# A change to a kernel

A Trainium2 kernel in raw Bass. Each change is traced through the code before it is run; then its result is given, and at the end why.

## The inputs

From the reference program:

~~~python
D_MODEL = 1024
BATCH = 1
SEQ = 1024
DEPTH = 2
DEC_BATCH = 8
DEC_SEQ = 16
PAST_LEN = 128
CHUNK = 64
Q_BLOCK = 128
N_MIXERS = 2
N_MLA = (DEPTH + 1) // 2
N_SB = DEPTH // 2
MLA_HEADS = 8
MLA_NOPE = 128
MLA_ROPE = 64
MLA_V = 128
MLA_Q_LORA = 512
MLA_KV_LORA = 256
MLA_IN = MLA_Q_LORA + MLA_KV_LORA + MLA_ROPE
ROPE_THETA = 10000.0
SB_HEADS = 16
SB_HEAD_DIM = 64
SB_WIDTH = SB_HEADS * SB_HEAD_DIM
D_FF = 4 * D_MODEL
EPS = 1e-6
kernel_name = 'hybrid_mla_stickbreaking_streaming_step'
_drawn_inputs = setup_inputs
def setup_inputs(seed: int = 0) -> dict:
    key = jax.random.key(seed)
    ks = jax.random.split(key, 24)
    f32 = jnp.float32
    def w(k, shape, fan_in):
        return jax.random.normal(k, shape, f32) * (fan_in ** -0.5)
    def gain(k, shape):
        return 1.0 + 0.1 * jax.random.normal(k, shape, f32)
    return {
        'x_prompt': jax.random.normal(ks[0], (BATCH, SEQ, D_MODEL), f32),
        'x_sample': jax.random.normal(ks[1], (DEC_BATCH, DEC_SEQ, D_MODEL), f32),
        'cache_mla_ckv': jax.random.normal(ks[2], (N_MLA, DEC_BATCH, PAST_LEN, MLA_KV_LORA), f32),
        'cache_mla_krope': jax.random.normal(ks[3], (N_MLA, DEC_BATCH, PAST_LEN, MLA_ROPE), f32),
        'cache_sb_k': jax.random.normal(ks[4], (N_SB, DEC_BATCH, PAST_LEN, SB_HEADS, SB_HEAD_DIM), f32),
        'cache_sb_v': jax.random.normal(ks[5], (N_SB, DEC_BATCH, PAST_LEN, SB_HEADS, SB_HEAD_DIM), f32),
        'norm_mix': gain(ks[6], (DEPTH, D_MODEL)),
        'norm_mlp': gain(ks[7], (DEPTH, D_MODEL)),
        'norm_final': gain(ks[8], (D_MODEL,)),
        'mla_w_in': w(ks[9], (N_MLA, D_MODEL, MLA_IN), D_MODEL),
        'mla_g_q': gain(ks[10], (N_MLA, MLA_Q_LORA)),
        'mla_w_qb': w(ks[11], (N_MLA, MLA_Q_LORA, MLA_HEADS * (MLA_NOPE + MLA_ROPE)), MLA_Q_LORA),
        'mla_g_kv': gain(ks[12], (N_MLA, MLA_KV_LORA)),
        'mla_w_kvb': w(ks[13], (N_MLA, MLA_KV_LORA, MLA_HEADS * (MLA_NOPE + MLA_V)), MLA_KV_LORA),
        'mla_w_o': w(ks[14], (N_MLA, MLA_HEADS * MLA_V, D_MODEL), MLA_HEADS * MLA_V),
        'sb_w_in': w(ks[15], (N_SB, D_MODEL, 3 * SB_WIDTH), D_MODEL),
        'sb_w_o': w(ks[16], (N_SB, SB_WIDTH, D_MODEL), SB_WIDTH),
        'mlp_w_up': w(ks[17], (DEPTH, D_MODEL, D_FF), D_MODEL),
        'mlp_w_down': w(ks[18], (DEPTH, D_FF, D_MODEL), D_FF),
    }
def setup_inputs(seed=0):
    import zlib
    import numpy as np
    out = dict(_drawn_inputs(seed))
    spreads = {}
    factors = {'mla_g_q': 3.319}
    for name, (base, spread) in spreads.items():
        noise = np.random.default_rng([zlib.crc32(name.encode()), seed]).standard_normal(out[name].shape)
        drawn = base * np.exp(spread * noise) if base else spread * noise
        out[name] = __import__('jax').numpy.asarray(drawn.astype(out[name].dtype))
    for name, factor in factors.items():
        out[name] = (out[name] * factor).astype(out[name].dtype)
    return out
~~~

## The kernel

This version passes the check below. Parts that the changes do not touch are left out, as marked.

~~~python
from contextlib import ExitStack
import numpy as np
import concourse.bass as bass
from concourse import mybir
F32 = mybir.dt.float32
F32R = mybir.dt.float32r
BF16 = mybir.dt.bfloat16
ACT = mybir.ActivationFunctionType
ALU = mybir.AluOpType
AX = mybir.AxisListType
P = 128
D_MODEL = 1024
KT = D_MODEL // P
SEQ = 1024
DEC_BATCH, DEC_SEQ, PAST = 8, 16, 128
NPT = SEQ // P
NT = NPT + 1
TOK = NT * P
HEADS, NOPE, ROPE, VDIM = 8, 128, 64, 128
Q_LORA, KV_LORA = 512, 256
QT, CT = Q_LORA // P, KV_LORA // P
MLA_IN = Q_LORA + KV_LORA + ROPE
SB_HEADS, SB_DIM = 16, 64
# ... lines 24 to 27 left out
MLA_SCALE = float((NOPE + ROPE) ** -0.5)
SB_SCALE = float(SB_DIM ** -0.5)
# ... lines 30 to 35 stand in the diff
    return ap.bitcast(F32)
def product(pe, out, w, m, start, stop, resumed=False):
# ... lines 38 to 42 left out
class Signal:
    def __init__(self, nc, name, credit=0):
        self.sem, self.credit = nc.alloc_semaphore(name), credit
    def start(self, engine):
        engine.sem_inc(self.sem, self.credit)
# ... lines 48 to 53 stand in the diff
        x_in = [sb(f"a_x{u}", [P, D_MODEL]) for u in range(2)]
        square_junk = sb("a_junk", [P, D_MODEL])
        xn = sb("a_xn", [P, D_MODEL])
        gain_x = sb("a_gain_x", [P, D_MODEL])
        gain_q = sb("a_gain_q", [P, Q_LORA])
        gain_kv = sb("a_gain_kv", [P, KV_LORA])
        cos_t = sb("a_cos", [P, NT, ROPE])
        sin_t = sb("a_sin", [P, NT, ROPE])
        h_t = [[sb(f"a_h{u}{s}", [P, KT, P], F32R) for s in "hl"] for u in range(2)]
# ... lines 63 to 74 left out
        qr = sb("a_qr", [P, HEADS * 2 * ROPE])
        qr_cos = sb("a_qrc", [P, HEADS * ROPE])
        qr_sin = sb("a_qrs", [P, HEADS * ROPE])
        qr_stack = [sb(f"a_qrst{u}", [P, HEADS, P], F32R) for u in range(2)]
# ... lines 79 to 82 left out
        bank = ctx.enter_context(nc.psum_tensor("a_ps", [P, 8, 512], F32))
        xt, a1, a2, cqt, ckt, qrp, qrt = (bank[:, 0:2, :], bank[:, 2, :], bank[:, 3, :], bank[:, 4, :],
                                          bank[:, 5, :], bank[:, 6, :], bank[:, 7, :])
# ... lines 86 to 99 stand in the diff
                 [(w_qr_raw[:, k, :], *(w[:, k, :] for w in w_qr)) for k in range(QT)]
        w_lo = [s["a_w_lo_pool"], s["a_w_lo_dve"]]
# ... lines 102 to 106 left out
        def _(sp):
            def load_x(t):
                if t >= 2:
                    sp.wait_ge(s["a_xn"], t - 1)
                sp.dma_start(x_in[t % 2][:], x_rows[t]).then_inc(s[f"a_x{t % 2}"], 16)
            def load_w(n):
                if n < KT:
                    dst, src = pieces[n][0], io["mla_w_in"][0, n * P:(n + 1) * P, :]
                else:
                    k = n - KT
                    src = io["mla_w_qb"][0, k * P:(k + 1) * P, :].rearrange(
                        "p (h c) -> p h c", h=HEADS)[:, :, NOPE:]
                    dst = pieces[n][0].rearrange("p (h c) -> p h c", h=HEADS)
                sp.dma_start(dst, src).then_inc(w_arrived[n], 16)
# ... lines 121 to 128 left out
            for dst, src in (
# ... lines 130 to 134 left out
                sp.dma_start(dst, src).then_inc(s["a_const"], 16)
            for n in range(KT, NW):
                load_w(n)
            def store(t):
# ... lines 139 to 145 left out
                sp.dma_start(k_out, kr[t % 2][:, 0:ROPE]).then_inc(s[f"a_st{t % 2}"], 16)
            def store_q(t):
                sp.wait_ge(s["a_qrt_lo"], 2 * (t + 1))
# ... lines 149 to 162 left out
            sp.wait_ge(s["a_next_w"], 48)
        @block.scalar
        def _(act):
# ... lines 166 to 178 left out
            def latents_hi(t):
                act.wait_ge(s["a_cqt"], t + 1)
                act.copy(cqT[0][:, :, t * P:(t + 1) * P],
                         cqt.rearrange("p (k c) -> p k c", k=QT)).then_inc(s["a_cq_hi"], 1)
# ... lines 183 to 186 left out
            def q_rope_hi(t, b):
# ... lines 188 to 190 left out
                act.copy(qr_stack[t % 2][:, 4 * b:4 * b + 4, :], rotary_bank(t, b).rearrange(
                    "p (k c) -> p k c", k=4)).then_inc(s["a_qrt_hi"], 1)
            def weights_hi(n):
                act.wait_ge(w_arrived[n], 16)
                raw, hi, _ = pieces[n]
                act.copy(hi, raw).then_inc(s["a_w_hi"], 1)
# ... lines 197 to 205 left out
            for t in range(NT):
# ... lines 207 to 221 left out
                act.wait_ge(s["a_cq_sq"], t + 1)
                act.activation(square_junk[:, 0:KV_LORA], a2[:, 0:KV_LORA], ACT.Square,
# ... lines 224 to 229 stand in the diff
                    q_rope_hi(t, b)
        @block.gpsimd
        def _(pool):
# ... lines 233 to 241 left out
            def weights_rest(n):
                pool.wait_ge(s["a_w_hi"], n + 1)
                raw, hi, lo = pieces[n]
                pool.tensor_tensor(lo, raw, f32(hi), ALU.subtract).then_inc(w_lo[0], 1)
# ... lines 246 to 257 left out
        def _(dve):
            def normalise_x(t):
# ... lines 260 to 262 left out
                dve.scalar_tensor_tensor(out=xn[:], in0=x_in[t % 2][:], scalar=rs[:, t, 0:1],
                                         in1=gain_x[:], op0=ALU.mult, op1=ALU.mult).then_inc(s["a_xn"], 1)
            def h_lo(t):
                for b in range(2):
                    dve.wait_ge(s["a_h_hi"], 2 * t + b + 1)
                    dst = [h_t[t % 2][i][:, 4 * b:4 * b + 4, :] for i in range(2)]
                    dve.tensor_tensor(dst[1], xt[:, b, :].rearrange("p (k c) -> p k c", k=4),
                                      f32(dst[0]), ALU.subtract).then_inc(s["a_h_lo"], 1)
            def latents_lo(t):
                cols = slice(t * P, (t + 1) * P)
                dve.wait_ge(s["a_cq_hi"], t + 1)
                dve.tensor_tensor(cqT[1][:, :, cols], cqt.rearrange("p (k c) -> p k c", k=QT),
                                  f32(cqT[0][:, :, cols]), ALU.subtract).then_inc(s["a_cq_lo"], 1)
                dve.wait_ge(s["a_ck_hi"], 2 * (t + 1))
                dve.tensor_tensor(ckvT[1][:, :, cols], ckt[:, 0:CT * P].rearrange("p (k c) -> p k c", k=CT),
                                  f32(ckvT[0][:, :, cols]), ALU.subtract).then_inc(s["a_ck_lo"], 1)
                dve.tensor_tensor(krT[1][:, cols], ckt[:, CT * P:CT * P + P],
                                  f32(krT[0][:, cols]), ALU.subtract).then_inc(s["a_ck_lo"], 1)
            def rotate(out, parts, src, heads, t, mul_sem, done_sem, waits):
# ... lines 282 to 290 left out
                twice = [x.rearrange("p (h o c) -> p h o c", h=heads, o=1).broadcast_to(
# ... lines 292 to 294 left out
            def q_rope_lo(t, b):
                dve.wait_ge(s["a_qrt_hi"], 2 * t + b + 1)
                low = qr_stack[t % 2][ROPE:P, 4 * b:4 * b + 4, :]
                dve.tensor_tensor(low, rotary_bank(t, b)[ROPE:P, :].rearrange("p (k c) -> p k c", k=4),
                                  f32(low), ALU.subtract).then_inc(s["a_qrt_lo"], 1)
            def weights_rest(n):
                dve.wait_ge(s["a_w_hi"], n + 1)
                raw, hi, lo = pieces[n]
                dve.tensor_tensor(lo, raw, f32(hi), ALU.subtract).then_inc(w_lo[1], 1)
# ... lines 304 to 312 left out
            def rotate_queries(t):
                waits = [("a_qr", t + 1)]
                if t >= 1:
                    waits += [("a_qrot", t), ("a_qrt", 2 * t)]
                rotate(qr[:], (qr_cos[:], qr_sin[:]), queries_bank(t), HEADS, t, "a_qr_mul", "a_qrot", waits)
            for t in range(NT):
# ... lines 319 to 335 left out
                dve.scalar_tensor_tensor(out=ckv[t % 2][:], in0=a2[:, 0:KV_LORA],
                                         scalar=rs[:, t, 2:3], in1=gain_kv[:],
                                         op0=ALU.mult, op1=ALU.mult).then_inc(s["a_ckv"], 1)
                waits = [("a_kr", t)] if t >= 1 else []
                rotate(kr[t % 2][:], (kr_cos[:], kr_sin[:]), a2[:, KV_LORA:KV_LORA + ROPE], 1, t,
# ... lines 341 to 354 stand in the diff
                pe.wait_ge(s["a_xn"], t + 1)
                for b in range(2):
                    if t >= 1:
                        pe.wait_ge(s["a_h_lo"], 2 * (t - 1) + b + 1)
                    for k in range(4):
                        last = pe.transpose(xt[:, b, k * P:(k + 1) * P],
                                            xn[:, (4 * b + k) * P:(4 * b + k + 1) * P], ident[:])
                    last.then_inc(s["a_xt"], 1)
# ... lines 363 to 382 left out
            def transpose_rotary(t, b):
                pe.wait_ge(s["a_qrot"], t + 1)
                if rotary_bank(t, b) is qrt and 2 * t + b >= 1:
                    pe.wait_ge(s["a_qrt_lo"], 2 * t + b - (t == NT - 1))
                for k in range(4):
                    h = 4 * b + k
                    last = pe.transpose(rotary_bank(t, b)[:, k * P:(k + 1) * P], qr[:, h * P:(h + 1) * P], ident[:])
                last.then_inc(s["a_qrt"], 1)
            def project(t, out, c0, c1, done, emptied):
# ... lines 392 to 394 left out
                for k in range(KT):
                    if t == 0:
                        pe.wait_ge(w_lo[k % 2], k // 2 + 1)
                    last = product(pe, out[:, 0:c1 - c0], [h[:, k, :] for h in h_t[t % 2]],
                                   [w[:, k, c0:c1] for w in w_in], k == 0, k == KT - 1)
                last.then_inc(s[done], 1)
# ... lines 401 to 409 stand in the diff
                    transpose_latents(t - 1)
                project(t, a2, Q_LORA, MLA_IN, "a_a2", [("a_kr", t)] if t else [])
                if t >= 2:
                    transpose_rotary(t - 2, 1)
                if t == 1:
                    for w in w_lo:
                        pe.wait_ge(w, NW // 2)
# ... lines 417 to 427 stand in the diff
    first = P if keys == 640 else 0
    chunks, at = [], first
# ... lines 430 to 432 left out
        at = end
# ... lines 434 to 443 left out
def raw_weights(nc, ctx):
    return [ctx.enter_context(nc.sbuf_tensor(f"raw_{n}", shape, F32)) for n, shape in (
        ("wq", [P, QT, 2, NOPE]), ("wkv", [P, CT, 2, NOPE + VDIM]))]
def load_raw_weights(sp, io, raw, i, wq_in, wkv_in):
    for a in range(2):
        sp.dma_start(raw[0][:, :, a, :], io["mla_w_qb"][0].rearrange(
# ... lines 450 to 456 stand in the diff
    QK = Q_TASKS + K_TASKS
    WEIGHTS_AT = 6
    TAIL = {13: (0, 1), 14: (2, 3), 15: (4, 5, 6, 7), 16: (8, 9)}
    with nc.cleanup_on_exit(), ExitStack() as ctx:
        def sb(name, shape, dt=F32):
            return ctx.enter_context(nc.sbuf_tensor(name, shape, dt))
        wq_raw, wkv_raw = raw
        wq = [sb(f"b_wq{s}", [P, QT, 2, NOPE], F32R) for s in "hl"]
        wkv = [sb(f"b_wkv{s}", [P, CT, 2, NOPE + VDIM], F32R) for s in "hl"]
        qn = [sb(f"b_qn{s}", [P, 2, TOK], F32R) for s in "hl"]
        kn = [sb(f"b_kn{s}", [P, 2, SEQ], F32R) for s in "hl"]
        v = [sb(f"b_v{s}", [P, NPT, 2 * VDIM], F32R) for s in "hl"]
        qr = sb("b_qr", [P, 2, SEQ], F32R)
        prob = [sb(f"b_p{u}", [P, SEQ]) for u in range(3)]
        pt = [[sb(f"b_pt{u}{s}", [P, NPT, GQ], F32R) for s in "hl"] for u in range(2)]
# ... lines 472 to 474 left out
        w_four = sb("b_w_four", [P, CT, 4, NOPE + VDIM])
        w_two = raw[0][:].rearrange("p k a c -> p (k a c)").rearrange("p (k n) -> p k n", k=CT)
        bank = ctx.enter_context(nc.psum_tensor("b_ps", [P, 8, 512], F32))
        score = [bank[:, 2 * u:2 * u + 2, :].rearrange("p b c -> p (b c)") for u in range(2)]
        cqT, ckvT, krT, ident = io["cqT"], io["ckvT"], io["krT"], io["ident"]
        def signal(name, credit=0):
            return Signal(nc, name, credit)
        wq_in, wkv_in, qr_in = signal("b_wq_in"), signal("b_wkv_in"), signal("b_qr_in")
        w_hi, w_lo = signal("b_w_hi"), signal("b_w_lo")
        proj = signal("b_proj", 1)
# ... lines 485 to 504 left out
        def _(sp):
            def load_weights(i):
                load_raw_weights(sp, io, raw, i, wq_in.sem, wkv_in.sem)
            def load_rotary(i):
                sp.dma_start(f32(qr[:]), scratch["qr"][bass.ds(2 * i, 2), :, 0:SEQ].rearrange(
                    "h p c -> p h c")).then_inc(qr_in.sem, 16)
            def store(i, g):
                o_done.wait(sp, i * GROUPS + g + 1)
                cols = slice((g % 4) * GQ, (g % 4 + 1) * GQ)
                sp.dma_start(scratch["oT"][2 * i + g // 4, :, cols], o_st[g % 2][:]).then_inc(
                    o_out[g % 2].sem, 16)
            for x in o_out:
                x.start(sp)
            sp.sem_inc(wq_in.sem, 32)
            sp.sem_inc(wkv_in.sem, 16)
            sp.wait_ge(q_rope_out[0].sem, 16 * ((NT + 1) // 2))
            sp.wait_ge(q_rope_out[1].sem, 16 * (NT // 2))
            load_rotary(0)
            w_lo.wait(sp, 2)
            load_weights(1)
            def body(i, more_weights, more_pairs):
                for g in range(GROUPS - 1):
                    store(i, g)
                if more_weights:
                    w_lo.wait(sp, 2 * (i + 2))
                    load_weights(i + 2)
                if more_pairs:
# ... lines 532 to 537 stand in the diff
                sp.dma_start(w_four[:].rearrange("p k h c -> p k (h c)"), rows[:, :, 0:four]).then_inc(
                    smp_w_in.sem, 16)
                w_lo.wait(sp, 2 * PAIRS)
                sp.dma_start(w_two, rows[:, :, four:four + 2 * (NOPE + VDIM)]).then_inc(smp_w_in.sem, 16)
            with sp.Fori(0, PAIRS - 2) as i:
# ... lines 543 to 548 stand in the diff
        def _(act):
            exp_done.start(act)
            o_done.start(act)
            def project_hi(i, n):
                proj.wait(act, PROJ * i + n + 1)
                ps = project_bank(n)
                if n < Q_TASKS:
# ... lines 556 to 559 left out
                elif n < Q_TASKS + K_TASKS:
                    a, c = (n - Q_TASKS) // 2, (n - Q_TASKS) % 2
                    act.copy(kn[0][:, a, c * 512:(c + 1) * 512], ps).then_inc(proj_hi.sem, 1)
                else:
                    t = 2 * (n - Q_TASKS - K_TASKS)
                    act.copy(v[0][:, t:t + 2, :], ps.rearrange("p (t c) -> p t c", t=2)).then_inc(
                        proj_hi.sem, 1)
# ... lines 567 to 572 stand in the diff
                def exponential(n):
                    first, _, used = score_columns(n % NPT)
# ... lines 575 to 590 left out
                def output(g):
                    pv_done.wait(act, GROUPS * i + g + 1)
                    o_out[g % 2].wait(act, 16 * (GROUPS // 2 * i + g // 2))
# ... lines 594 to 599 left out
                for n in range(STEPS):
# ... lines 601 to 609 left out
                    for m in TAIL.get(n, ()) if not last else ():
                        project_hi(i + 1, m)
# ... lines 612 to 618 stand in the diff
        @block.vector
        def _(dve):
# ... lines 621 to 626 stand in the diff
            def project_lo(i, n):
                proj_hi.wait(dve, PROJ * i + n + 1)
                if n < Q_TASKS and n % 3 == 2:
                    q_smp_done.wait(dve, 2 * i + n // 3 + 1)
                ps = project_bank(n)
                if n < Q_TASKS:
                    a, c = n // 3, n % 3
                    out, hi, src = (*(x[:, a, c * 384:(c + 1) * 384] for x in qn[::-1]), ps[:, 0:384])
                elif n < Q_TASKS + K_TASKS:
                    a, c = (n - Q_TASKS) // 2, (n - Q_TASKS) % 2
                    out, hi, src = (*(x[:, a, c * 512:(c + 1) * 512] for x in kn[::-1]), ps)
                else:
                    t = 2 * (n - Q_TASKS - K_TASKS)
                    out, hi, src = (*(x[:, t:t + 2, :] for x in v[::-1]),
                                    ps.rearrange("p (t c) -> p t c", t=2))
                dve.tensor_tensor(out, src, f32(hi), ALU.subtract).then_inc(proj_lo.sem, 1)
# ... lines 643 to 648 stand in the diff
                def maximum(n):
                    first, _, used = score_columns(n % NPT)
# ... lines 651 to 664 left out
                def transposed_lo(n):
                    g, at = n // 2, (n % 2) * P
                    for j, task in enumerate(transpose_tasks(n)):
# ... lines 668 to 671 left out
                        dve.tensor_tensor(lo, task_bank(m)[:, 0:len(task) * P].rearrange(
                            "p (s c) -> p s c", c=P), f32(hi), ALU.subtract).then_inc(t_lo.sem, 1)
# ... lines 674 to 680 left out
                for n in range(STEPS):
# ... lines 682 to 685 left out
                    if n == WEIGHTS_AT and not last:
                        weights_lo(i + 1)
                    transposed_lo(n)
                    for m in TAIL.get(n, ()) if not last else ():
# ... lines 690 to 696 stand in the diff
        @block.tensor
        def _(pe):
            proj.start(pe)
            pv_done.start(pe)
            def project(i, n, first=False):
                if n < 4 and not first:
                    exp_done.wait(pe, STEPS * i + n // 2 - 1)
                elif n >= 4:
                    reused = n - 4 if n < QK - 2 else n - 3 if n >= QK + 1 else None
                    if reused is not None:
                        proj_lo.wait(pe, PROJ * i + reused + 1)
# ... lines 708 to 727 left out
                last.then_inc(proj.sem, 1)
            def body(i, is_last):
# ... lines 730 to 764 left out
                proj_lo.wait(pe, PROJ * i + QK - 3)
                qr_in.wait(pe, 16 * (i + 1))
                scores(0)
                proj_lo.wait(pe, PROJ * i + QK - 2)
# ... lines 769 to 772 left out
                for n in range(STEPS):
                    if n + 3 < STEPS:
                        scores(n + 3)
                    if n == 0:
                        proj_lo.wait(pe, PROJ * (i + 1))
# ... lines 778 to 783 left out
                    if n == min(TAIL) and not is_last:
                        w_lo.wait(pe, 2 * (i + 2))
                    for m in TAIL.get(n, ()) if not is_last else ():
                        project(i + 1, m)
# ... lines 788 to 810 stand in the diff
            hi = sb(f"c_wo{u}h", [P, D_MODEL], F32R)
            with nc.sbuf_tensor(f"c_wo{u}r", [P, D_MODEL], F32) as part:
# ... lines 813 to 819 stand in the diff
        pT.append(sb("c_pT1", [P, 2, P]))
        stat = sb("c_stat", [P, DEC_BATCH, 4])
        sb("c_pad", [P, 608])
        o_all = sb("c_o", [P, HEADS, P])
        latent = wkT[:].rearrange("p h k c -> p k h c")
        w_two = raw[0][:].rearrange("p k a c -> p (k a c)").rearrange("p (k n) -> p k n", k=CT)
        def w_kvb(k, h):
            if h < 4:
                return w_four[:, k, h, :]
            if h < 6:
                return w_two[:, k, (h - 4) * (NOPE + VDIM):(h - 3) * (NOPE + VDIM)]
            return raw[1][:, k, h - 6, :]
# ... lines 832 to 838 stand in the diff
        recip, normed, t_done, t_out = (signal(f"c_{n}") for n in ("rc", "nd", "t", "to"))
        pv_done, lat_out, o_done, o_out = (signal(f"c_{n}") for n in ("pv", "lo", "o", "oo"))
        w_o_in = [signal(f"c_wo_in{u}") for u in range(KT)]
        w_o_hi, w_o_lo = signal("c_wo_hi"), signal("c_wo_lo")
# ... lines 843 to 855 stand in the diff
            for u in range(KT):
                sp.dma_start(w_o_raw[u][:], w_o[u * P:(u + 1) * P, :]).then_inc(w_o_in[u].sem, 16)
            o_out.wait(sp, 2)
            sp.dma_start(scratch["oT"][:, :, SMP].rearrange("h p c -> p h c"), o_all[:]).then_inc(
                stored.sem, 16)
        @block.scalar
        def _(act):
# ... lines 863 to 866 left out
            for j in range(4):
                qa_done.wait(act, j + 1)
                act.copy(qa[:, j // 2, :, 4 * (j % 2):4 * (j % 2) + 4, :],
                         bank[:, 4 + j, :].rearrange("p (h b q) -> p b h q", h=4, b=DEC_BATCH)).then_inc(
# ... lines 871 to 883 left out
            def latents(b):
                pv_done.wait(act, b + 1)
                act.copy(latent[:, :, :, b * DEC_SEQ:(b + 1) * DEC_SEQ],
                         bank[:, 6 + b % 2, 0:CT * P].rearrange("p (k h q) -> p k h q", k=CT, h=HEADS)).then_inc(
# ... lines 888 to 891 left out
            for b in range(DEC_BATCH):
# ... lines 893 to 902 left out
                act.copy(pT[b % 2][0:DEC_SEQ, 1, :], bank[0:DEC_SEQ, 4 + b % 2, P:2 * P]).then_inc(
# ... lines 904 to 907 left out
            for j in range(2):
                o_done.wait(act, j + 1)
                act.copy(o_all[:, 4 * j:4 * j + 4, :], bank[:, 4 + j, :].rearrange(
                    "p (h c) -> p h c", h=4)).then_inc(o_out.sem, 1)
        @block.gpsimd
        def _(pool):
            for u in range(KT):
                w_o_hi.wait(pool, u + 1)
                hi, lo = w_o_split[u]
                pool.tensor_tensor(lo[:], w_o_raw[u][:], f32(hi[:]), ALU.subtract).then_inc(w_o_lo.sem, 1)
# ... lines 918 to 949 left out
        def _(pe):
# ... lines 951 to 964 left out
            def keys(b):
# ... lines 966 to 969 left out
                pe.transpose(bank[:, b % 2, CT * P:(CT + 1) * P],
                             cache_r[:, b, :, :].rearrange("p i c -> p (i c)"), ident[:]).then_inc(kt_done.sem, 1)
# ... lines 972 to 988 left out
            def values(b):
# ... lines 990 to 992 left out
                for k in range(CT):
                    out = bank[:, 6 + b % 2, k * P:(k + 1) * P]
                    pe.matmul(out, cache_c[:, b, k * P:(k + 1) * P], pT[b % 2][:, 0, :], start=True, stop=False)
# ... lines 996 to 1008 stand in the diff
                if b >= 1:
                    values(b - 1)
                if b + 2 < DEC_BATCH:
                    scores(b + 2)
                transposes(b)
            values(DEC_BATCH - 1)
            lat_out.wait(pe, DEC_BATCH)
            t_out.wait(pe, 2 * DEC_BATCH)
            for j in range(2):
                for c in range(4):
                    h = 4 * j + c
                    for k in range(CT):
                        last = pe.matmul(bank[:, 4 + j, c * P:(c + 1) * P], w_kvb(k, h)[:, NOPE:],
                                         latent[:, k, h, :], start=k == 0, stop=k == CT - 1)
# ... lines 1023 to 1029 stand in the diff
                 ("P7", "S3", "T3"), ("P3", "S4", "B22"), ("P4", "A22", "T4"))
TOKEN_OPERANDS = tuple(a for _, a, _ in DOWN_PRODUCTS)
WEIGHT_OPERANDS = tuple(b for _, _, b in DOWN_PRODUCTS) + ("B12",)
HALF_TOK = SEQ // 2
QUARTER = NPT // 2
def tokens_split(nc, ctx, name):
    hi = ctx.enter_context(nc.sbuf_tensor(f"{name}_h", [P, KT, TOK], F32R))
# ... lines 1037 to 1039 left out
def output_and_mlp_stage(nc, io, scratch, layer, w_o, loaded, made, load_x, tokens, next_gain, prompt_out, sample_out):
# ... lines 1041 to 1043 left out
    X_PIECES = ((0, 2), (2, 4), (4, 6), (6, 8))
# ... lines 1045 to 1051 left out
    with nc.cleanup_on_exit(), ExitStack() as ctx:
        def place(n, shape, at, dt=F32):
# ... lines 1054 to 1058 left out
        def signal(n, credit=0):
            return Signal(nc, f"{name}_{n}", credit)
# ... lines 1061 to 1096 left out
        token_shape, shape = [P, 2, 2 * P], [P, 2, HALF_TOK]
# ... lines 1098 to 1120 left out
        bank = ctx.enter_context(nc.psum_tensor(f"{name}_ps", [P, 8, 512], F32))
# ... lines 1122 to 1125 left out
        w_hi, w_lo = signal("whi"), [signal("wlo_pool"), signal("wlo_dve")]
# ... lines 1127 to 1226 left out
        def _(sp):
            def load_w_o(k):
                sp.dma_start(w_o_raw[k], w_o[k * P:(k + 1) * P, :]).then_inc(w_in[k].sem, 16)
            def load_outputs(g):
                a, b = O_PIECES[g]
                stored = 16 * (SB_HEADS // 2) + 16
# ... lines 1233 to 1251 left out
            def load_rows(n):
                tiles = slice(*X_PIECES[n])
# ... lines 1254 to 1343 left out
            def reload_x(i):
                tiles = (slice(0, 2), slice(2, 4), slice(4, 6), slice(6, 8), slice(8, 9))[i]
# ... lines 1346 to 1404 left out
        def _(act):
# ... lines 1406 to 1459 left out
            def keep_part(p, i):
                src = up_banks(p)[0]
# ... lines 1462 to 1710 left out
        def _(dve):
# ... lines 1712 to 1793 left out
            def join(p, i):
                alpha, beta, delta, _ = up_banks(p)
                src, kept_part, out, ready, freed = (
# ... lines 1797 to 1802 left out
            def activate(p, i):
                slot, src = ((0, z[0]), (1, z[1]), (2, relu), (3, z[0]))[i]
# ... lines 1805 to 2228 left out
    k = [ctx.enter_context(nc.sbuf_tensor(f"{name}_k{s}", [P, 2, SEQ], F32R)) for s in "hl"]
# ... lines 2230 to 2246 left out
def sb_input_stage(nc, io, scratch, h_t, sample, ahead, last_rows):
# ... lines 2248 to 2250 left out
    PAIRS_W = WIDTH // P
    COLS = TOK // 3
# ... lines 2253 to 2275 left out
    with nc.cleanup_on_exit(), ExitStack() as ctx:
        def sb(name, shape, dt=F32, stack=ctx):
            return stack.enter_context(nc.sbuf_tensor(name, shape, dt))
        def signal(name, credit=0):
            return Signal(nc, name, credit)
# ... lines 2281 to 2292 left out
        half_st = [[sb(f"d_half{u}{s}", [P, WIDTH], F32R) for s in "hl"] for u in range(3)]
        bank = ctx.enter_context(nc.psum_tensor("d_ps", [P, 8, 512], F32))
        w_in = [signal(f"d_w_in{u}") for u in range(2 * PIECES)]
        w_hi, w_lo = signal("d_w_hi"), [signal("d_wlo_dve"), signal("d_wlo_pool")]
# ... lines 2297 to 2317 left out
        def _(sp):
# ... lines 2319 to 2332 left out
            def store_halves(n):
                kind, g, t = TASKS[n]
                for s in range(2):
                    src = f32(half_st[n % 3][s][:])
                    if kind == "q":
                        dst = scratch["sb_q"][PAIRS_W * g + t // 3, s, :, (t % 3) * COLS:(t % 3 + 1) * COLS]
                        src = src[:, 0:COLS]
                    else:
                        a = PAIRS_W * (g - 2)
                        dst = scratch["sb_k"][a:a + PAIRS_W, s, :, t * P:(t + 1) * P].rearrange("h p c -> p h c")
                        src = src.rearrange("p (h c) -> p h c", h=PAIRS_W)
# ... lines 2344 to 2371 left out
        def _(act):
            def weights_hi(piece):
                if piece >= len(ahead):
                    w_in[piece % (2 * PIECES)].wait(act, 16 * loads(piece))
                act.copy(w[piece % (2 * PIECES)][1][:], raw_piece(piece)).then_inc(w_hi.sem, 1)
# ... lines 2377 to 2471 left out
class SbSchedule:
    PAIRS = SB_HEADS // 2
# ... lines 2474 to 2538 left out
def sb_attention_stage(nc, io, scratch, first_pair, sample, w_o, rows_in, o_out, smp_stored):
# ... lines 2540 to 2543 left out
    HALF = S.PAIRS // 2
    ROWS = 2 * DEC_SEQ
    SMP = slice(SEQ, TOK)
    with nc.cleanup_on_exit(), ExitStack() as ctx:
        def sb(name, shape, dt=F32):
            return ctx.enter_context(nc.sbuf_tensor(name, shape, dt))
        def signal(name, credit=0):
            return Signal(nc, name, credit)
# ... lines 2552 to 2575 left out
        bank = ctx.enter_context(nc.psum_tensor("e_ps", [P, 8, 512], F32))
# ... lines 2577 to 2794 left out
        def _(pool):
            weighted.start(pool)
            weighted_s.start(pool)
            def queries(i, f):
                b, half = batch(i, f), slice(f % 2 * HALF, (f % 2 + 1) * HALF)
                shape = [P, HALF, 2, DEC_SEQ]
# ... lines 2801 to 3010 left out
def build(nc, io):
    with nc.cleanup_on_exit(), ExitStack() as ctx:
        def sb(name, shape, dt=F32):
            return ctx.enter_context(nc.sbuf_tensor(name, shape, dt))
# ... lines 3015 to 3018 left out
        scratch = {
            "qr": nc.dram_tensor("scratch_qr", (HEADS, P, TOK), F32, kind="Internal").ap(),
            "oT": nc.dram_tensor("scratch_oT", (KT, P, TOK), F32, kind="Internal").ap(),
        }
        for name, shape in (("sb_q", (SB_HEADS // 2, 2, P, TOK)), ("sb_k", (SB_HEADS // 2, 2, P, SEQ))):
            scratch[name] = nc.dram_tensor(f"scratch_{name}", shape, F32, kind="Internal").ap()
        for name, shape in (("x", (NT, P, D_MODEL)), ("u", (7, PAIRS_FF, P, HALF_TOK)),
                            ("us", (2, PAIRS_FF, P, 2, P))):
            scratch[name] = nc.dram_tensor(f"scratch_{name}", shape, F32, kind="Internal").ap()
        q_rope_out = [Signal(nc, f"st_qr{u}") for u in range(2)]
        mla_out = [Signal(nc, f"st_mla{u}", 16) for u in range(2)]
        mla_smp_out, sb_rows_out = Signal(nc, "st_mla_smp"), Signal(nc, "st_sb_rows")
        sb_out, sb_smp_out = [Signal(nc, f"st_sb{u}", 16) for u in range(4)], Signal(nc, "st_sb_smp")
        with ExitStack() as mla:
            io["cqT"] = [mla.enter_context(nc.sbuf_tensor(f"cqT{s}", [P, QT, TOK], F32R)) for s in "hl"]
            io["ckvT"] = [mla.enter_context(nc.sbuf_tensor(f"ckvT{s}", [P, CT, TOK], F32R)) for s in "hl"]
            io["krT"] = [mla.enter_context(nc.sbuf_tensor(f"krT{s}", [P, TOK], F32R)) for s in "hl"]
# ... lines 3036 to 3043 stand in the diff
            tokens = tokens_split(nc, first, "h0")
            ahead = output_and_mlp_stage(nc, io, scratch, 0, io["mla_w_o"][0], [], w_o_made, True, tokens,
                                         io["norm_mix"][1:2, :], [], mla_smp_out)
            with ExitStack() as heads:
                sample = sample_rows(nc, heads, "d")
                first_pair = sb_input_stage(nc, io, scratch, tokens[1], sample, ahead, sb_rows_out)
        w_o_loaded = sb_attention_stage(nc, io, scratch, first_pair, sample, io["sb_w_o"][0], sb_rows_out, sb_out,
# ... lines 3051 to 3086 left out
    arrays, io = {}, {}
# ... lines 3088 to 3092 left out
    for name, shape in _OUTS:
        io[name] = nc.dram_tensor(name, shape, F32, kind="ExternalOutput").ap()
# ... lines 3095 to 3097 left out
~~~

## The check

Each version is built for the chip and then run in the instruction-level simulator with its race detector on. The run must end, and the outputs must be finite and agree with the reference within bounds. A version can fail by a data race, a semaphore race, a deadlock, NaN or inf, wrong values, a read of memory that it has not written, or a refusal by the build. The simulator fills memory that was never written with NaN and refuses most reads of bytes that still belong to an earlier tile.

## Change 1, to the kernel above

~~~diff
--- before.py
+++ after.py
@@ -30,6 +30,7 @@
 MASKED = -1e30
 KEYS = PAST + DEC_SEQ
 GQ = 2 * P
+KIB = 1024
 def semaphores(nc, names):
     return {n: nc.alloc_semaphore(n) for n in names.split()}
 def f32(ap):
@@ -48,6 +49,7 @@
     def wait(self, engine, count):
         engine.wait_ge(self.sem, count + self.credit)
 def mla_input_stage(nc, io, scratch, raw, q_rope_out):
+    next_at = nc.sbuf_base + 4 * KIB
     with nc.cleanup_on_exit(), ExitStack() as ctx:
         def sb(name, shape, dt=F32):
             return ctx.enter_context(nc.sbuf_tensor(name, shape, dt))
@@ -86,14 +88,16 @@
         def queries_bank(t):
             return a1 if t == NT - 1 else qrp
         def rotary_bank(t, b):
-            return {(NT - 2, 1): xt[:, 0, :], (NT - 1, 1): a2}.get((t, b), qrt)
+            return {(NT - 2, 1): xt[:, 0, :], (NT - 1, 0): cqt, (NT - 1, 1): a2}.get((t, b), qrt)
         s = semaphores(nc, """a_const a_gain a_ident a_x0 a_x1 a_w_hi a_w_lo_pool a_w_lo_dve a_half a_sq a_mean a_rs a_xn a_xt
             a_h_hi a_h_lo a_a1 a_a2 a_cq_sq a_cq_mean a_cq_rs a_kv_sq a_kv_mean a_kv_rs a_cq a_ckv
             a_kr_mul a_kr a_cqt a_ckt a_cq_hi a_cq_lo a_ck_hi a_ck_lo a_qr a_qr_mul a_qrot a_qrt
-            a_qrt_hi a_qrt_lo a_next_w a_st0 a_st1""")
+            a_qrt_hi a_qrt_lo a_next_w a_next_hi a_st0 a_st1""")
         s.update({f"a_stq{u}": x.sem for u, x in enumerate(q_rope_out)})
         cqT, ckvT, krT = io["cqT"], io["ckvT"], io["krT"]
         ident = io["ident"]
+        wq_first = [nc.alloc_sbuf_tensor_at(f"a_next_wq{u}", [P, QT, 2, NOPE], F32R, offset=next_at + 4 * KIB * u)
+                    for u in range(2)]
         NW = KT + QT
         w_arrived = [nc.alloc_semaphore(f"a_w{n}") for n in range(NW)]
         pieces = [(w_in_raw[:, k, :], *(w[:, k, :] for w in w_in)) for k in range(KT)] + \
@@ -224,6 +228,9 @@
                                accum_out=sums[:, t, 2:3]).then_inc(s["a_kv_sq"], 1)
                 if t >= 2:
                     q_rope_hi(t - 2, 1)
+            act.wait_ge(s["a_next_w"], 48)
+            act.wait_ge(s["a_xn"], NT - 1)
+            act.copy(wq_first[0][:], raw[0][:]).then_inc(s["a_next_hi"], 1)
             latents_hi(NT - 1)
             for t in (NT - 2, NT - 1):
                 for b in range(2):
@@ -341,14 +348,16 @@
                        "a_kr_mul", "a_kr", waits)
                 if t >= 2:
                     q_rope_lo(t - 2, 1)
-                if t >= 1:
+                if 1 <= t < NT - 1:
                     rotate_queries(t - 1)
+            dve.wait_ge(s["a_next_hi"], 1)
+            dve.tensor_tensor(wq_first[1][:], raw[0][:], f32(wq_first[0][:]), ALU.subtract)
             latents_lo(NT - 1)
-            for b in range(2):
-                q_rope_lo(NT - 2, b)
+            rotate_queries(NT - 2)
             rotate_queries(NT - 1)
-            for b in range(2):
-                q_rope_lo(NT - 1, b)
+            for t in (NT - 2, NT - 1):
+                for b in range(2):
+                    q_rope_lo(t, b)
         @block.tensor
         def _(pe):
             def transpose_x(t):
@@ -401,9 +410,11 @@
             pe.wait_ge(s["a_ident"], 16)
             transpose_x(0)
             for t in range(NT):
-                if t + 1 < NT:
+                if 1 <= t < NT - 1:
                     transpose_x(t + 1)
                 project(t, a1, 0, Q_LORA, "a_a1", [("a_cq", t)] if t else [])
+                if t == 0:
+                    transpose_x(1)
                 if t >= 2:
                     transpose_rotary(t - 2, 0)
                 if t >= 1:
@@ -417,11 +428,10 @@
                 if t >= 1:
                     rotary_queries(t - 1)
             transpose_latents(NT - 1)
-            for b in range(2):
-                transpose_rotary(NT - 2, b)
             rotary_queries(NT - 1)
-            for b in range(2):
-                transpose_rotary(NT - 1, b)
+            for t in (NT - 2, NT - 1):
+                for b in range(2):
+                    transpose_rotary(t, b)
 def score_columns(q):
     used = (q + 1) * P
     keys = max(used, 2 * P)
@@ -450,7 +460,12 @@
             "(k p) (h c) -> p k h c", p=P, h=HEADS)[:, :, 2 * i + a, 0:NOPE]).then_inc(wq_in, 16)
     sp.dma_start(raw[1][:].rearrange("p k a c -> p k (a c)"), io["mla_w_kvb"][0].rearrange(
         "(k p) n -> p k n", p=P)[:, :, bass.ds(i * 2 * (NOPE + VDIM), 2 * (NOPE + VDIM))]).then_inc(wkv_in, 16)
-def mla_attention_stage(nc, io, scratch, raw, q_rope_out, o_out):
+def sample_inputs(nc):
+    at = nc.sbuf_base
+    tiles = [nc.alloc_sbuf_tensor_at(f"c_{n}", shape, F32, offset=at + skip * KIB) for n, shape, skip in (
+        ("cache_r", [P, DEC_BATCH, 2, ROPE], 0), ("qr_in", [P, HEADS, P], 4), ("cache_c", [P, DEC_BATCH, KV_LORA], 8))]
+    return (*tiles, Signal(nc, "c_cache"), Signal(nc, "c_qrl"))
+def mla_attention_stage(nc, io, scratch, raw, smp_in, q_rope_out, o_out):
     PAIRS = HEADS // 2
     Q_TASKS, K_TASKS, V_TASKS = 2 * 3, 2 * 2, NPT // 2
     PROJ = Q_TASKS + K_TASKS + V_TASKS
@@ -532,6 +547,16 @@
                     s_done.wait(sp, STEPS * (i + 1))
                     load_rotary(i + 1)
                 store(i, GROUPS - 1)
+            def load_sample_inputs():
+                cache_r, qr_in, cache_c, cache_in, qr_loaded = smp_in
+                proj.wait(sp, PROJ * PAIRS)
+                sp.dma_start(cache_c[:], io["cache_mla_ckv"][0].rearrange("b s c -> s b c")).then_inc(
+                    cache_in.sem, 16)
+                for twice in range(2):
+                    sp.dma_start(cache_r[:, :, twice, :], io["cache_mla_krope"][0].rearrange(
+                        "b s c -> s b c")).then_inc(cache_in.sem, 16)
+                sp.dma_start(qr_in[:], scratch["qr"][:, :, SEQ:TOK].rearrange("h p c -> p h c")).then_inc(
+                    qr_loaded.sem, 16)
             def load_sample_weights():
                 rows = io["mla_w_kvb"][0].rearrange("(k p) n -> p k n", p=P)
                 four = 4 * (NOPE + VDIM)
@@ -543,6 +568,7 @@
                 body(i, True, True)
             body(PAIRS - 2, False, True)
             load_sample_weights()
+            load_sample_inputs()
             body(PAIRS - 1, False, False)
             smp_w_in.wait(sp, 32)
         @block.scalar
@@ -567,6 +593,8 @@
             def weights_hi(i):
                 wq_in.wait(act, 32 * (i + 1))
                 act.copy(wq[0][:], wq_raw[:]).then_inc(w_hi.sem, 1)
+                wkv_hi(i)
+            def wkv_hi(i):
                 wkv_in.wait(act, 16 * (i + 1))
                 act.copy(wkv[0][:], wkv_raw[:]).then_inc(w_hi.sem, 1)
             def body(i, last):
@@ -612,7 +640,8 @@
                 output(GROUPS - 1)
                 for m in TAIL[STEPS] if not last else ():
                     project_hi(i + 1, m)
-            weights_hi(0)
+            act.sem_inc(w_hi.sem, 1)
+            wkv_hi(0)
             for n in range(QK):
                 project_hi(0, n)
             pairs(act, body)
@@ -621,6 +650,7 @@
             nmax.start(dve)
             proj_lo.start(dve)
             t_lo.start(dve)
+            dve.sem_inc(w_lo.sem, 1)
             for u in range(2):
                 for x in pt[u]:
                     dve.memset(f32(x[:, 0, 0:P]), 0.0).then_inc(zero_done.sem, 1)
@@ -643,6 +673,8 @@
             def weights_lo(i):
                 w_hi.wait(dve, 2 * i + 1)
                 dve.tensor_tensor(wq[1][:], wq_raw[:], f32(wq[0][:]), ALU.subtract).then_inc(w_lo.sem, 1)
+                wkv_lo(i)
+            def wkv_lo(i):
                 w_hi.wait(dve, 2 * i + 2)
                 dve.tensor_tensor(wkv[1][:], wkv_raw[:], f32(wkv[0][:]), ALU.subtract).then_inc(w_lo.sem, 1)
             def body(i, last):
@@ -690,7 +722,7 @@
                         project_lo(i + 1, m)
                 for m in TAIL[STEPS] if not last else ():
                     project_lo(i + 1, m)
-            weights_lo(0)
+            wkv_lo(0)
             for n in range(QK):
                 project_lo(0, n)
             pairs(dve, body)
@@ -788,23 +820,24 @@
                 values(GROUPS - 1)
                 for m in TAIL[STEPS] if not is_last else ():
                     project(i + 1, m)
-            w_lo.wait(pe, 2)
+            w_lo.wait(pe, 1)
             for n in range(QK):
+                if n == Q_TASKS:
+                    w_lo.wait(pe, 2)
                 project(0, n, True)
             pairs(pe, body)
     return w_four
-def mla_sample_stage(nc, io, scratch, w_four, raw, w_o, mla_out, stored):
+def mla_sample_stage(nc, io, scratch, w_four, raw, smp_in, w_o, mla_out, stored):
     assert (PAST + DEC_SEQ - 1) // CHUNK <= PAST // CHUNK
     with nc.cleanup_on_exit(), ExitStack() as ctx:
         def sb(name, shape, dt=F32):
             return ctx.enter_context(nc.sbuf_tensor(name, shape, dt))
         def signal(name, credit=0):
             return Signal(nc, name, credit)
+        cache_r, qr_in, cache_c, cache_in, qr_loaded = smp_in
+        sb("c_in", [P, 4 * KIB])
+        new_c = sb("c_new_c", [DEC_SEQ, DEC_BATCH, KV_LORA])
         wkT = sb("c_wkT", [P, HEADS, CT, P])
-        cache_c = sb("c_cache_c", [P, DEC_BATCH, KV_LORA])
-        new_c = sb("c_new_c", [DEC_SEQ, DEC_BATCH, KV_LORA])
-        cache_r = sb("c_cache_r", [P, DEC_BATCH, 2, ROPE])
-        qr = sb("c_qr", [P, DEC_BATCH, HEADS, DEC_SEQ])
         pT = [sb("c_pT0", [P, 2, P])]
         w_o_raw, w_o_split = [], []
         for u in range(KT):
@@ -813,7 +846,7 @@
                 pass
             w_o_raw.append(part)
             w_o_split.append((hi, sb(f"c_wo{u}l", [P, D_MODEL], F32R)))
-        qr_in = sb("c_qr_in", [P, HEADS, P])
+        qr = sb("c_qr", [P, DEC_BATCH, HEADS, DEC_SEQ])
         qa = sb("c_qa", [P, CT, DEC_BATCH, HEADS, DEC_SEQ])
         keysT = [sb(f"c_keysT{u}", [P, CT + 1, KEYS]) for u in range(2)]
         prob = [sb(f"c_p{u}", [P, KEYS]) for u in range(2)]
@@ -832,7 +865,7 @@
         bank = ctx.enter_context(nc.psum_tensor("c_ps", [P, 8, 512], F32))
         q_smp, ckvT, krT, ident = io["q_smp"], io["ckvT"], io["krT"], io["ident"]
         SMP = slice(SEQ, TOK)
-        cache_in, qr_loaded, qr_ready = (signal(f"c_{n}") for n in ("cache", "qrl", "qrr"))
+        new_in, qr_ready = signal("c_new"), signal("c_qrr")
         wt_done, wt_out, qa_done, qa_out = (signal(f"c_{n}") for n in ("wt", "wto", "qad", "qao"))
         kt_done, kt_past, kt_new = (signal(f"c_{n}") for n in ("kt", "ktp", "ktn"))
         s_done, nmax, nbias, exp_done = (signal(f"c_{n}") for n in ("s", "nm", "nb", "e"))
@@ -843,13 +876,7 @@
         block = ctx.enter_context(nc.Block())
         @block.sync
         def _(sp):
-            sp.dma_start(qr_in[:], scratch["qr"][:, :, SMP].rearrange("h p c -> p h c")).then_inc(
-                qr_loaded.sem, 16)
-            for dst, src in ((cache_c[:], io["cache_mla_ckv"][0].rearrange("b s c -> s b c")),
-                             (cache_r[:, :, 0, :], io["cache_mla_krope"][0].rearrange("b s c -> s b c")),
-                             (cache_r[:, :, 1, :], io["cache_mla_krope"][0].rearrange("b s c -> s b c")),
-                             (new_c[:], io["new_s_ckv"][0].rearrange("b s c -> s b c"))):
-                sp.dma_start(dst, src).then_inc(cache_in.sem, 16)
+            sp.dma_start(new_c[:], io["new_s_ckv"][0].rearrange("b s c -> s b c")).then_inc(new_in.sem, 16)
             stores = 16 * (HEADS // 2) * GROUPS // 2
             sp.wait_ge(mla_out[0].sem, mla_out[0].credit + stores)
             sp.wait_ge(mla_out[1].sem, mla_out[1].credit + stores)
@@ -996,13 +1023,14 @@
                     last = pe.matmul(out, new_c[:, b, k * P:(k + 1) * P], pT[b % 2][0:DEC_SEQ, 1, :],
                                      start=False, stop=True)
                 last.then_inc(pv_done.sem, 1)
-            cache_in.wait(pe, 64)
+            cache_in.wait(pe, 48)
             keys(0)
             keys(1)
             qa_out.wait(pe, 4)
             qr_ready.wait(pe, 1)
             scores(0)
             scores(1)
+            new_in.wait(pe, 16)
             for b in range(DEC_BATCH):
                 if b + 2 < DEC_BATCH:
                     keys(b + 2)
@@ -1023,7 +1051,6 @@
                 last.then_inc(o_done.sem, 1)
     return w_o_split
 PAIRS_FF = D_FF // (2 * P)
-KIB = 1024
 U_STORED = ("A11", "A22", "A12", "S1", "S2", "S3", "S4")
 OPERANDS_UP = ("A11", "A12", "A21", "A22", "S1", "S2", "S3", "S4")
 DOWN_PRODUCTS = (("P1", "A11", "B11"), ("P2", "A12", "B21"), ("P6", "S2", "T2"), ("P5", "S1", "T1"),
@@ -3036,8 +3063,9 @@
             raw = raw_weights(nc, mla)
             mla_input_stage(nc, io, scratch, raw, q_rope_out)
             io["q_smp"] = mla.enter_context(nc.sbuf_tensor("q_smp", [P, HEADS, P], F32))
-            w_four = mla_attention_stage(nc, io, scratch, raw, q_rope_out, mla_out)
-            w_o_made = mla_sample_stage(nc, io, scratch, w_four, raw, io["mla_w_o"][0], mla_out, mla_smp_out)
+            smp_in = sample_inputs(nc)
+            w_four = mla_attention_stage(nc, io, scratch, raw, smp_in, q_rope_out, mla_out)
+            w_o_made = mla_sample_stage(nc, io, scratch, w_four, raw, smp_in, io["mla_w_o"][0], mla_out, mla_smp_out)
         io["x_at"] = nc.sbuf_base
         io["x"] = sb("x", [P, NT, D_MODEL])
         with ExitStack() as first:
~~~

### Trace

1. Hunks in order.
- `KIB` moves to the top of the file.
- `next_at = nc.sbuf_base + 4 * KIB` is taken on entry to `mla_input_stage`.
- `rotary_bank` sends (8,0) to `cqt` (bank 4). Semaphore `a_next_hi` is new, as are two placed tiles `wq_first`, F32R, 4 KiB each.
- ACT: after the loop, waits on `a_next_w` and `a_xn`, then a copy `raw[0]` to `wq_first[0]`.
- DVE: `rotate_queries(7)` leaves the loop; a subtract into `wq_first[1]` is added; the tail is reordered.
- PE: `transpose_x(1)` follows the first `project`; `rotary_queries(8)` precedes the transposes of tile 7.
- `sample_inputs`: three placed tiles, two outer semaphores.
- Attention stage: SP loads those tiles; the split of pair 0's `wq` is replaced by `sem_inc`; PE waits 1, then 2.
- Sample stage: `c_in` reserves space, tiles are reordered, `new_in` is split from `cache_in`.
- `build` passes `smp_in`.

2. Where is `wq_first`? Stage a allocates from its entry base: `a_x0` 0-4 KiB, `a_x1` 4-8, `a_junk` 8-12, `a_xn` 12-16. So `wq_first[0]` lies on `a_x1` and `wq_first[1]` on `square_junk`. After the stage, `q_smp` (8*128*4 = 4096 bytes) takes 0-4 KiB, and `b_wq` h and l (4*2*128*4 = 4096 each) take 4-8 and 8-12. The bytes match in address, shape and dtype.

3. Is `a_x1` dead when ACT copies? It holds odd tiles, the last being t=7. `act.wait_ge(s["a_xn"], NT - 1)` asks for 8, the increment of `normalise_x(7)`. Tile 8 goes to `x_in[0]`. ACT's own reads come earlier on its queue. The WAR closes on that wait.

4. Is `square_junk` dead when DVE writes it? The last square shown is in ACT's loop at t=8, ahead of the new copy. DVE waits `a_next_hi` 1, posted by that copy, and the Trainium skill's PSUM page states that the ScalarE queue is strict FIFO. No later square appears in the tail. The same wait covers the read of `wq_first[0]`, and through ACT's `a_next_w` wait, the read of `raw[0]`.

5. Can `a_next_w` reach 48 at that point? SP ends with `sp.wait_ge(s["a_next_w"], 48)`, but the issuing lines are in 149-162, left out. If the loads came behind `store_q(7)`, which waits `a_qrt_lo` 16, a cycle would form, since ACT's tail feeds that count. If they precede it, no cycle. The printed lines show neither order, so this stays an unseen risk.

6. Tail of stage a, traced. PE: `transpose_latents(8)`, `rotary_queries(8)`, then transposes (7,0), (7,1), (8,0), (8,1). DVE: `latents_lo(8)`, rotate 7, rotate 8, four `q_rope_lo`. ACT: copy, `latents_hi(8)`, four `q_rope_hi`.
- (7,0) waits `a_qrot` 8 (rotate 7) and, being in `qrt`, `a_qrt_lo` 14, given by `q_rope_lo(6,1)` in DVE's loop at t=8.
- (7,1) is in `xt[:, 0, :]`, with no `qrt` wait. `a_qrt` becomes 16.
- rotate 8 waits `a_qr` 9, `a_qrot` 8, `a_qrt` 16: all earlier on PE or DVE. The single buffer `qr` is therefore not overwritten early.
- (8,0) and (8,1) wait `a_qrot` 9.
No printed cycle.

7. Does (8,0) collide in bank 4? `cqt` is read by ACT (`a_cq_hi`) and DVE in `latents_lo(8)`, which waits `a_cq_hi` 9. rotate 8 follows on DVE, so `a_qrot` 9 implies both readers are done before PE writes. For (7,1), `xt` was emptied by `h_lo(8)`, which precedes tile 8's products. (8,1) in `a2` is also behind `a_qrot` 9, after DVE's reads of `a2`. The old exception `- (t == NT - 1)` no longer matters, since no tile-8 bank is `qrt`.

8. In the loop at t=8, does anything need rotate 7? `transpose_rotary(6, b)` needs `a_qrot` 7, given at DVE's t=7. The body of `rotary_queries` is left out; even a wait for 8 in tile 8's call would be met, because DVE does rotate 7 after `latents_lo(8)` without needing `rotary_queries(8)`.

9. `transpose_x(1)` now follows `project(0, a1)`. That project waits `w_lo[k % 2]` up to 4 on each. If DVE or ACT took tile 1's `h_lo` or `h_hi` ahead of the first eight weight splits, a hang would follow. Those lines (197-221, 304-335) are left out. At other t the order is unchanged: t=1..7 calls `transpose_x(2..8)`; every tile is transposed once.

10. Stage b counts. `w_hi`: sem_inc 1 plus `wkv_hi(0)` makes 2; `wkv_lo(0)` waits 2; `weights_lo(1)` waits 3, as posted. `w_lo`: DVE's sem_inc makes 1, before `wkv_lo(0)` in program order, so PE's wait for 1 can only be met by it first; at n=6 it waits 2. Q tasks read only `wq`. SP waits 2 before reloading `raw`, which covers `raw[1]`; `raw[0]` was last read in the earlier stage. `wq_in` holds the credit 32 and pair 1 waits 64. Agrees.

11. Who writes `b_wq` before PE's first read? `wq_first` under another name, in the previous block. The DVE subtract carries no increment, but later DVE instructions do (`a_qrt_lo`), and `store_q` waits for them; VectorE's queue is strict FIFO on the same PSUM page. What the block exit adds is not printed. The bytes are written, so NaN fill is not what is read.

12. `sample_inputs` at the base after `q_smp`: `cache_r` 8*2*64*4 = 4 KiB on `wq` h, `qr_in` 4 KiB on `wq` l, `cache_c` 8 KiB on both `wkv` halves (4 KiB each). SP waits `proj` PROJ*PAIRS = 56 (57 with credit). This is the last projection of pair 3, and PE waited `w_lo` before these, so splits and reads of the weights are all done.

13. Can that wait stall SP? The V tasks of pair 3 finish before n=0's `proj_lo.wait(pe, PROJ * (i + 1))`. Pair 3's rotary load and the last store of pair 2 were issued in `body(PAIRS - 2)`. No output of pair 3 is needed first. The scratch read follows SP's own `q_rope_out` waits of 80 and 64, covering nine tiles. The local name `qr_in` shadows the signal only inside that function.

14. Sample stage. `c_in` is 4096*4 = 16384 bytes, exactly the placed tiles. Ahead of the `w_o` tiles: old 8+8+8+4+4+1 = 33 KiB, new 16+8+8+1 = 33 KiB. `qr` replaces `qr_in`, 4 KiB each; so `w_o` addresses and the later layout stay. `cache_in` gets 3*16 = 48 and PE waits 48; `new_c` is read in `values`, behind `new_in` 16. `qr_loaded` gets 16 as before.

15. Legality: ACT copy and DVE subtract to F32R in SBUF have the form of `weights_hi` and `weights_lo`. All loads are plain DMAs.

16. Weighing: the printed lines show no fault. The riskiest access is the write of `wq_first[0]` over `a_x1`, closed by `act.wait_ge(s["a_xn"], NT - 1)`. The remaining exposure is a hang, from the unseen place of the `a_next_w` loads or of the first weight splits. The forecast is a pass.

Verdict before the run: it passes the check (chance of passing: 75 in 100).

### Result

The version read memory that it had not written, or went out of bounds.

~~~text
RuntimeError: Attempt to read data for sbuf tensor b_wqh (id: 59) accessed memory that's potentially conflicting with
  - a_next_wq0_49 (line 99, 
~~~

## Trying a fix

The read is made through `b_wqh` (id 59), but its bytes belong to `a_next_wq0_49`; the message is cut after "(line 99, ". Stage a writes the split of pair 0 through `wq_first`, at base + 4 KiB and + 8 KiB. In stage b, `q_smp` takes the first 4096 bytes and the two `b_wq` tiles take those same 8 KiB. Change 1 replaced `weights_hi(0)` and `weights_lo(0)` by increments, so nothing writes `b_wqh` before PE's first Q task reads it. Equal address, shape and dtype do not make it the same tensor. The `b_wq` low half has the same slip. A repair has to read both halves through the tensors that wrote them, as `smp_in` and `raw` are handed on, while still reserving their 8 KiB. Splitting pair 0 again would undo the change.

~~~diff
--- before.py
+++ after.py
@@ -433,4 +433,5 @@
                 for b in range(2):
                     transpose_rotary(t, b)
+    return wq_first
 def score_columns(q):
     used = (q + 1) * P
@@ -466,5 +467,5 @@
         ("cache_r", [P, DEC_BATCH, 2, ROPE], 0), ("qr_in", [P, HEADS, P], 4), ("cache_c", [P, DEC_BATCH, KV_LORA], 8))]
     return (*tiles, Signal(nc, "c_cache"), Signal(nc, "c_qrl"))
-def mla_attention_stage(nc, io, scratch, raw, smp_in, q_rope_out, o_out):
+def mla_attention_stage(nc, io, scratch, raw, wq, smp_in, q_rope_out, o_out):
     PAIRS = HEADS // 2
     Q_TASKS, K_TASKS, V_TASKS = 2 * 3, 2 * 2, NPT // 2
@@ -477,5 +478,5 @@
             return ctx.enter_context(nc.sbuf_tensor(name, shape, dt))
         wq_raw, wkv_raw = raw
-        wq = [sb(f"b_wq{s}", [P, QT, 2, NOPE], F32R) for s in "hl"]
+        sb("b_wq", [P, 2 * QT * 2 * NOPE])
         wkv = [sb(f"b_wkv{s}", [P, CT, 2, NOPE + VDIM], F32R) for s in "hl"]
         qn = [sb(f"b_qn{s}", [P, 2, TOK], F32R) for s in "hl"]
@@ -3062,8 +3063,8 @@
             io["krT"] = [mla.enter_context(nc.sbuf_tensor(f"krT{s}", [P, TOK], F32R)) for s in "hl"]
             raw = raw_weights(nc, mla)
-            mla_input_stage(nc, io, scratch, raw, q_rope_out)
+            wq_first = mla_input_stage(nc, io, scratch, raw, q_rope_out)
             io["q_smp"] = mla.enter_context(nc.sbuf_tensor("q_smp", [P, HEADS, P], F32))
             smp_in = sample_inputs(nc)
-            w_four = mla_attention_stage(nc, io, scratch, raw, smp_in, q_rope_out, mla_out)
+            w_four = mla_attention_stage(nc, io, scratch, raw, wq_first, smp_in, q_rope_out, mla_out)
             w_o_made = mla_sample_stage(nc, io, scratch, w_four, raw, smp_in, io["mla_w_o"][0], mla_out, mla_smp_out)
         io["x_at"] = nc.sbuf_base
~~~

Every pair now writes and reads its Q weights through the two placed tensors, so the first reads find bytes that their own tensors wrote. `b_wq` reserves 2*4*2*128*4 = 8192 bytes, so later addresses stay. No count changes. The new risk is use of a placed handle after stage a's cleanup; `w_four` is already used after its own stage. The DVE subtract without an increment could still show as a race, and later stages have not been reached. A pass is likelier. Chance of passing: 82 in 100.

The patched version passed the check.

The pass bears out that the refusal hung on tensor names. The patch quiets the check while the program does the same as before: same addresses, operations and waits, so nothing of the change is given up. The reader, "PE's first Q task", was likely rather than shown, since `project`'s loads and matmuls are left out. The run does not show that the DVE subtract without an increment is ordered by more than the left-out block exit, and the patched version was not run on a chip.

## Why change 1 failed

The deciding rule is the check's own: the simulator refuses most reads of bytes that still belong to an earlier tile. Before the change `weights_hi(0)` and `weights_lo(0)` wrote both halves under the names that stage b reads, so the bytes had changed owner before the first read.

By the code's arithmetic a chip would find the intended bytes at the same address: this fault is the checker's objection only.

The trace in hindsight. Step 11 met the very place and closed it wrongly: "`wq_first` under another name, in the previous block", then "The bytes are written, so NaN fill is not what is read." It tested only for unwritten memory, though the check also refuses bytes of an earlier tile. Step 2 prepared this by ending at "The bytes match in address, shape and dtype." Step 16 then concluded "the printed lines show no fault" and left only a hang as exposure, while the printed lines already show that nothing writes `b_wqh` before PE's first Q tasks. The read itself stands in left-out lines, but step 10 counts on it with "Q tasks read only `wq`".

The printed change held the contrast: `smp_in` carries the same handles from the stage that loads them to the stage that reads them.

Step 11 also leaned on strict FIFO for the subtract without an increment. The Trainium skill's VectorE page warns that in-order issue does not by itself make data visible. The patched version leaves that order unchanged.

The possible hangs of steps 5 and 9 rest on lines that the patch leaves alone, and the patched version ran to the end.

To carry over. When a change fills a buffer in one stage and reads it in the next, check that both use the same tensor handle; under this checker a new tensor at the same address does not inherit what an earlier name wrote.
